# A change to a kernel

A Trainium2 kernel in Tile. Each change is traced through the code before it is run; then its result is given, and at the end why.

## The inputs

From the reference program:

~~~python
D_MODEL = 1024
BATCH = 1
SEQ = 256
DEPTH = 1
D_MIX = D_MODEL
GDN_WIDTH = D_MIX // 2
GDN_HEAD_DIM = 128
GDN_HEADS = GDN_WIDTH // GDN_HEAD_DIM
GDN_CHUNK = 64
LRU_WIDTH = D_MIX - GDN_WIDTH
LRU_BLOCKS = 8
LRU_BLOCK_DIM = LRU_WIDTH // LRU_BLOCKS
LRU_C = 8.0
CONV_WIDTH = 4
D_FF = 4 * D_MODEL
EPS = 1e-6
SPLIT_SIZES = (3 * GDN_WIDTH, GDN_WIDTH, GDN_HEADS, GDN_HEADS, LRU_WIDTH, LRU_WIDTH)
IN_COLS = sum(SPLIT_SIZES)
SPLIT_IDX = tuple(int(i) for i in np.cumsum(SPLIT_SIZES)[:-1])
DEPTH_2 = 2
CHUNK = 64
N_META = 16
SB_HEADS = 8
SB_HEAD_DIM = 64
SB_WIDTH = SB_HEADS * SB_HEAD_DIM
CONV_CH = D_MODEL // 2
CONV_K = 31
D_FF_2 = 2816
Q_BLOCK = 128
NORM_EPS = 1e-6
LN_EPS = 1e-5
IN_SIZES = [SB_WIDTH, SB_WIDTH, SB_WIDTH, CONV_CH, CONV_CH, D_MODEL, D_MODEL]
IN_SPLITS = [int(s) for s in np.cumsum(IN_SIZES)[:-1]]
IN_WIDTH = int(sum(IN_SIZES))
_drawn_inputs = setup_inputs
def setup_inputs(seed=0):
    out = dict(first_inputs(seed))
    for name, value in second_inputs(seed + 1).items():
        if name != "x":
            out[name + "_2"] = value
    return out
def setup_inputs(seed=0):
    import zlib
    import numpy as np
    out = dict(_drawn_inputs(seed))
    spreads = {}
    factors = {'norm_mix_w': 2.929,
     'gdn_norm_w': 5.903,
     'lru_conv_b': 7.718,
     'lru_gate_a_b': 64.0,
     'lru_gate_x_b': 64.0,
     'norm_mlp_w': 7.998,
     'conv_b_2': 3.571,
     'conv_ln_b_2': 6.682}
    for name, (base, spread) in spreads.items():
        noise = np.random.default_rng([zlib.crc32(name.encode()), seed]).standard_normal(out[name].shape)
        drawn = base * np.exp(spread * noise) if base else spread * noise
        out[name] = __import__('jax').numpy.asarray(drawn.astype(out[name].dtype))
    for name, factor in factors.items():
        out[name] = (out[name] * factor).astype(out[name].dtype)
    return out
~~~

## The kernel

This version passes the check below. Parts that the changes do not touch are left out, as marked.

~~~python
from contextlib import ExitStack
import concourse.bass as bass
import concourse.tile as tile
from concourse import mybir
from concourse._compat import with_exitstack
F32 = mybir.dt.float32
F32R = mybir.dt.float32r
BF16 = mybir.dt.bfloat16
I32 = mybir.dt.int32
AF = mybir.ActivationFunctionType
ALU = mybir.AluOpType
PSUM = bass.MemoryType.PSUM
NM = 16
T1 = 256
T2 = T1 + NM
KD = 8
FF1 = 32
FF2 = 22
CHUNK_COLS = 2048
MIX1 = 17100
MIX2 = 16200
XW = 320
SKEW = ((64, 0), (0, 32))
HSKEW = {"ff1": (56, 32), (0, 0): (56, 16), (1, 0): (56, 32), (0, 1): (56, 48), (1, 1): (56, 16)}
LEAD = 3
MINLEAD = 2
RAW = 3
TMPS = 9
FILL = 0.5
MARGIN = 0.0
AHEAD = 0.5
POOLED = [(("a", "b", "q", "k", "v", "gc", "gs"), 4), (("ys", "o2"), 2), (("yc", ), 1), (("o1b",), 2), (("K", "Q"), 8)]
LIMIT1 = 1.5
PAIRED = ("o2", "gate", "ff1")
PCUT = 6
LIMIT0 = 5.0
ORDER1 = [(c, t) for c in "kqxgvz" for t in range(4)]
def plan():
    jobs = []
    def add(kind, name, layer, col, ncol, kts):
        jobs.append((kind, name, layer, col, ncol, kts))
    full = [list(range(8))]
    def add_pair(*both):
        for ks in (list(range(PCUT)), list(range(PCUT, 8))):
            for tile_ in both:
                add(*tile_, 128, [ks])
    col0 = {"q": 0, "k": 512, "v": 1024, "z": 1536, "x": 2056, "g": 2568}
    for c, t in ORDER1:
        add(c.upper(), "w_in", 0, col0[c] + 128 * t, 128, full)
    for part in ("o1a", [4, 5, 6, 7]), ("o1b", [0, 1, 2, 3]):
        for m in range(8):
            add(part[0], "w_out", 0, 128 * m, 128, [part[1]])
    if "ff1" in PAIRED:
        add_pair(("ff1", "w_ff1", 0, 0), ("ff1", "w_ff1", 0, 128))
    for m in range(2 * ("ff1" in PAIRED), 32):
        add("ff1", "w_ff1", 0, 128 * m, 128, full)
    for m in range(8):
        add("ff2", "w_ff2", 0, 128 * m, 128, [list(range(8 * i, 8 * i + 8)) for i in range(4)])
    d22 = [list(range(0, 8)), list(range(8, 15)), list(range(15, 22))]
    half = [list(range(4))]
    for layer in range(2):
        if "gate" in PAIRED:
            add_pair(("gate", "ffn1_w_gate_2", layer, 0), ("up", "ffn1_w_up_2", layer, 0))
        for m in range("gate" in PAIRED, FF2):
            add("gate", "ffn1_w_gate_2", layer, 128 * m, 128, full)
            add("up", "ffn1_w_up_2", layer, 128 * m, 128, full)
# ... lines 67 to 88 left out
        if "gate" in PAIRED:
            add_pair(("gate", "ffn2_w_gate_2", layer, 0), ("up", "ffn2_w_up_2", layer, 0))
        for m in range("gate" in PAIRED, FF2):
            add("gate", "ffn2_w_gate_2", layer, 128 * m, 128, full)
            add("up", "ffn2_w_up_2", layer, 128 * m, 128, full)
# ... lines 94 to 114 left out
CST = {}
_n = 0
for _name, _w in (
# ... lines 118 to 120 left out
    + [(f"{n}.{l}", w) for l in range(2) for n, w in (
        ("ffn1_norm_2", 8), ("mix_norm_2", 8), ("ffn2_norm_2", 8), ("conv_w_2", 124), ("conv_b_2", 4),
        ("conv_ln_g_2", 4), ("conv_ln_b_2", 4))]
):
    CST[_name] = (_n, _w)
    _n += _w
NCST = _n
NMASK = 10
NLEV = 5
class Arena:
    def __init__(self, pool, size):
        self.ap = pool.tile([128, size], F32, name="arena")
        self.free_list = [(0, size)]
        self.top = 0
# ... lines 135 to 150 left out
    def fits(self, *dims):
        n = 1
        for d in dims:
            n *= d
        return any(s >= -(-n // 8) * 8 for _, s in self.free_list)
    def put(self, o, n):
        self.free_list.append((o, n))
        self.free_list.sort()
        merged = []
        for o, s in self.free_list:
            if merged and merged[-1][0] + merged[-1][1] == o:
                merged[-1] = (merged[-1][0], merged[-1][1] + s)
            else:
                merged.append((o, s))
        self.free_list = merged
class Block:
    def __init__(self, arena, o, n, dims):
        self.arena, self.o, self.n, self.dims = arena, o, n, dims
        size = 1
        for d in dims:
            size *= d
        ap = arena.ap[:, o:o + size]
        names = ["a", "b", "c", "d"][: len(dims)]
        if len(dims) > 1:
            ap = ap.rearrange(f"p ({' '.join(names)}) -> p {' '.join(names)}", **dict(zip(names, dims)))
        self.f = ap
    def done(self):
        self.arena.put(self.o, self.n)
LAT = 0.2
DEP = 0.13
class Flow:
    def __init__(self, gen=None):
        self.gen, self.t, self.eng, self.state = gen, 0.0, None, "P"
class Event:
    def __init__(self):
        self.t = None
# ... lines 187 to 196 left out
):
# ... lines 198 to 200 left out
    const = ctx.enter_context(tc.tile_pool(name="const", bufs=1))
    rawp = ctx.enter_context(tc.tile_pool(name="raw", bufs=RAW))
    whp = ctx.enter_context(tc.tile_pool(name="wh", bufs=LEAD + 2))
    wlp = ctx.enter_context(tc.tile_pool(name="wl", bufs=LEAD + 1))
    small = ctx.enter_context(tc.tile_pool(name="small", bufs=2))
    tmp = ctx.enter_context(tc.tile_pool(name="tmp", bufs=1))
    psum = ctx.enter_context(tc.tile_pool(name="psum", bufs=1, space=PSUM))
# ... lines 208 to 210 left out
    def op(eng, cost):
        f = cur[0]
        start = max(clk[eng], f.t + (LAT if f.eng != eng else DEP if eng == "V" else 0.0))
        clk[eng] = f.t = start + cost
        f.eng = eng
    def size(ap):
        n = 1
        for d in ap.shape[1:]:
            n *= d
        return n
    def in_psum(ap):
        return ap.tensor.name.startswith("bank")
    table = [False]
    def act(out, in_, func, scale=1.0, bias=None, accum=None):
        kw = {}
# ... lines 226 to 236 left out
    def cp(out, in_, scale=1.0):
        act(out, in_, AF.Copy, scale=scale)
    def tt(out, a, b, fn):
        nc.vector.tensor_tensor(out=out, in0=a, in1=b, op=fn)
        op("V", 0.07 + 0.00104 * size(out))
    def ts(out, a, s1, op0, s2=None, op1=None):
        if op1 is None:
            nc.vector.tensor_scalar(out=out, in0=a, scalar1=s1, scalar2=None, op0=op0)
        else:
            nc.vector.tensor_scalar(out=out, in0=a, scalar1=s1, scalar2=s2, op0=op0, op1=op1)
        op("V", 0.07 + 0.0006 * size(out))
    def stt(out, a, s, b, op0, op1):
        nc.vector.scalar_tensor_tensor(out=out, in0=a, scalar=s, in1=b, op0=op0, op1=op1)
        op("V", (0.07 if isinstance(s, float) else 0.13) + 0.00104 * size(out))
    def vcopy(out, a):
        nc.vector.tensor_copy(out=out, in_=a)
        op("V", 0.07 + 0.00104 * size(out))
    def recip(a):
        nc.vector.reciprocal(out=a, in_=a)
        op("V", 0.07 + 0.00104 * size(a))
    def pt(out, a, b, fn):
        nc.gpsimd.tensor_tensor(out=out, in0=a, in1=b, op=fn)
        op("G", 0.14 + 0.00215 * size(out))
    def scan(out, a, b, initial, op0, op1):
        nc.vector.tensor_tensor_scan(out=out, data0=a, data1=b, initial=initial, op0=op0, op1=op1)
        op("V", 0.07 + 0.00104 * size(out))
    def mm(out, lhsT, rhs, start=True, stop=True):
        nc.tensor.matmul(out, lhsT, rhs, start=start, stop=stop)
        op("P", (4 * max(size(lhsT), size(rhs)) if rhs.dtype == F32 else size(lhsT)) / 2400)
    def tr(out, in_, identity):
        nc.tensor.transpose(out, in_, identity)
        op("P", 2 * size(out) / 2400)
    MUL, ADD, SUB = ALU.mult, ALU.add, ALU.subtract
    free_banks = [psum.tile([128, 512], F32, name=f"bank{i}") for i in range(8)]
    def give(b):
        free_banks.append(b)
    flows = []
    def start_flow(gen, rank=0, limit=None):
        f = Flow(gen)
        f.limit = limit
        f.t, f.eng, f.rank = main.t, "P", rank
        flows.append(f)
        flows.sort(key=lambda f: f.rank)
        return f
    def hop(f):
        cur[0] = f
        try:
            f.state = next(f.gen)
        except StopIteration:
            flows.remove(f)
        cur[0] = main
    def ready(f):
        if f.state == "W":
            return True
        if f.limit is not None and clk["V"] > clk["P"] + f.limit:
            return False
        if f.state == "P":
            return f.t + LAT + MARGIN <= clk["P"]
        if f.state == "F":
            return clk["V"] <= clk["P"] + FILL
        return f.t <= max(clk["P"], clk["V"])
    def wait(*events):
        f = cur[0]
        for ev in events:
            while ev.t is None:
                yield "W"
            f.t = max(f.t, ev.t)
        yield "P"
    def note(ev):
        ev.t = cur[0].t
    def take(n=1):
        while len(free_banks) < n:
            yield "W"
    free_tmps = [tmp.tile([128, T2 + 8], F32, name=f"tmp{i}") for i in range(TMPS)]
    def slot():
        while not free_tmps:
            yield "W"
        return free_tmps.pop(0)
    def tick():
        for f in list(flows):
            if f in flows and ready(f):
                filler = f.state == "F"
                hop(f)
                if filler and f in flows:
                    flows.remove(f)
                    flows.append(f)
                    flows.sort(key=lambda f: f.rank)
        while st["split"] < min(st["unit"] + LEAD + 1, len(units)) and clk["V"] < clk["P"] + AHEAD:
            emit_split(st["split"])
    def force(cond):
        n = 0
        while not cond():
            n += 1
            assert n < 5000, "no flow can go on"
            for f in [f for f in flows if f.state == "W"]:
                if f in flows and f.state == "W":
                    hop(f)
            if cond():
                break
            c = [f for f in flows if f.state != "W"]
            if c:
                hop(min(c, key=lambda f: f.t))
    H = const.tile([128, KD, T2], F32, name="H")
    C = const.tile([128, NCST], F32, name="C")
    M = const.tile([128, 2, 128], F32, name="M")
    phase = ExitStack()
    pool1 = phase.enter_context(tc.tile_pool(name="mix1", bufs=1))
    LG = pool1.tile([128, 8, 128], F32, name="LG")
    LM = pool1.tile([128, NLEV, 128], F32, name="LM")
    arena = Arena(pool1, MIX1)
    ones = const.tile([128, 128], F32, name="ones")
    eps = const.tile([128, 1], F32, name="eps")
    mean512 = const.tile([128, 128], F32, name="mean512")
    onesrow = const.tile([128, T2], F32, name="onesrow")
    acc1 = const.tile([128, T2], F32, name="acc1")
    acc2 = const.tile([128, T2], F32, name="acc2")
    R = const.tile([128, T2], F32, name="R")
    R2 = const.tile([128, T2], F32, name="R2")
    R5 = const.tile([128, T2], F32, name="R5")
    RC = const.tile([128, 3], F32, name="RC")
    RP = const.tile([128, 3], F32, name="RP")
    RM = const.tile([128, 3], F32, name="RM")
    ident = M[:, 0]
    tri = M[:, 1]
    def cv(name, i=None):
        o, w = CST[name]
        return C[:, o:o + w] if i is None else C[:, o + i:o + i + 1]
# ... lines 364 to 367 left out
    def emit_dma(c):
        while st["dma"] <= min(c, len(chunks) - 1):
            i = st["dma"]
            off, cols = chunks[i]
            t = rawp.tile([128, CHUNK_COLS], F32, tag="raw", name="raw")
            nc.sync.dma_start(
                out=t[:, 0:cols], in_=wpack[off:off + 128 * cols].rearrange("(p c) -> p c", p=128)
            )
            raw[i] = t
            clk["D"] = max(clk["D"], done_t.get(i - RAW, 0.0)) + 0.00142 * cols
            raw_t[i] = clk["D"] + 2.0
            st["dma"] += 1
# ... lines 380 to 383 left out
    def emit_high(u):
        while st["high"] <= min(u, len(units) - 1):
# ... lines 386 to 389 left out
            h = whp.tile([128, 1024], F32R, tag="wh", name="wh")
# ... lines 391 to 398 left out
    def emit_split(u):
        while st["split"] <= min(u, len(units) - 1):
# ... lines 401 to 404 left out
            lo = wlp.tile([128, 1024], F32R, tag="wl", name="wl")
# ... lines 406 to 415 left out
            st["split"] += 1
            if i + 1 < len(units) and units[i + 1][2] != c:
                raw.pop(c)
                emit_dma(c + RAW - 1)
    job_no = [0]
    pairs = {}
    def job(kind, x, n, o=0, bank_=None, last=True, start=None):
# ... lines 423 to 426 left out
        if bank_ is None:
            if len(free_banks) < 3:
                force(lambda: len(free_banks) >= 3)
            bank_ = free_banks.pop(0)
        acc = bank_[:, 0:n]
# ... lines 432 to 434 left out
        for u in mine:
# ... lines 436 to 439 left out
            for i, k in enumerate(units[u][1]):
                if x.ev[k].t is None:
                    force(lambda: x.ev[k].t is not None)
                clk["P"] = max(clk["P"], x.ev[k].t + LAT)
                s = slice(128 * i, 128 * i + 128)
                xh, xl = x.hi(k, o, n), x.lo(k, o, n)
                nc.tensor.matmul(acc, h[:, s], xh, start=first and done == 0, stop=False)
                nc.tensor.matmul(acc, h[:, s], xl, start=False, stop=False)
                nc.tensor.matmul(acc, lo[:, s], xh, start=False, stop=last and done == total - 1)
                done += 1
                clk["P"] += 3 * n / 2400 + 0.007
# ... lines 451 to 453 left out
    def pair(kinds, x, n, o=0):
        banks = [job(kind, x, n, o, last=False) for kind in kinds]
        for kind, b in zip(kinds, banks):
            job(kind, x, n, o, bank_=b)
        return banks
    def split_scaled(src, g, hi, lo):
        act(hi, src, AF.Identity, scale=g)
        yield "V"
        stt(lo, src, g, hi.bitcast(F32), MUL, SUB)
    def split(src, hi, lo):
        cp(hi, src)
        yield "V"
        tt(lo, src, hi.bitcast(F32), SUB)
    def now(gen):
        for _ in gen:
            pass
    def rsqrt(s, n):
        y = small.tile([128, 16], F32, tag="rs_y", name="rs_y")[:, 0:n]
        t = small.tile([128, 16], F32, tag="rs_t", name="rs_t")[:, 0:n]
        ts(y.bitcast(I32), s.bitcast(I32), -0.5, MUL, float(0x5F3759DF), ADD)
        ts(s, s, -0.5, MUL)
        for i in range(3):
            tt(t, y, y, MUL)
            tt(t, t, s, MUL)
            stt(s if i == 2 else y, t, 1.5, y, ADD, MUL)
    def sumsq(src, acc, first, add=tt):
        n = src.shape[-1]
        if first:
            act(acc, src, AF.Square)
        else:
            t = yield from slot()
            act(t[:, 0:n], src, AF.Square)
            yield "V"
            add(acc, acc, t[:, 0:n], ADD)
            free_tmps.append(t)
    def starts(n):
        return (0, 128) if n == 256 else (0, NM, NM + 128)
    def tok_sums(acc, n):
        b = free_banks.pop(0)
        acc = acc if isinstance(acc, list) else [acc]
        for i, o in enumerate(starts(n)):
            for j, a in enumerate(acc):
                mm(b[:, i:i + 1], a[:, o:o + 128], ones[:, 0:1], j == 0, j == len(acc) - 1)
        return b, b[:, 0:len(starts(n))]
    def to_rows(r, n, out=None):
        b = free_banks.pop(0)
        for i, o in enumerate(starts(n)):
            e = min(128, (*starts(n), n)[i + 1] - o)
            mm(b[:, o:o + e], r[0:e, i:i + 1].to_broadcast([e, 128]), ident[0:e, 0:e])
        if out is None:
            return b
        cp(out, b[:, 0:n])
        give(b)
    def norm_rows(acc, n, inv, eps, out, src, ev, r=None):
        nb = len(starts(n))
        yield from wait(*src)
        yield from take()
        b, ps = tok_sums(acc, n)
        if r is None:
            r = small.tile([128, 16], F32, tag="nr", name="nr")[:, 0:nb]
        ts(r, ps, inv, MUL, eps, ADD)
        give(b)
        rsqrt(r, nb)
        yield "P"
        yield from take()
        to_rows(r, n, out)
        note(ev)
    def root_norm(accs, n, r):
        b, ps = tok_sums(accs, n)
        nb = len(starts(n))
        s = small.tile([128, 16], F32, tag="rn_s", name="rn_s")[:, 0:nb]
        y = small.tile([128, 16], F32, tag="rn_y", name="rn_y")[:, 0:nb]
        t = small.tile([128, 16], F32, tag="rn_t", name="rn_t")[:, 0:nb]
        act(y, ps, AF.Sqrt, scale=1.0 / 1024, bias=eps)
        ts(s, ps, -0.5 / 1024, MUL, -0.5e-6, ADD)
        give(b)
        recip(y)
        tt(t, y, y, MUL)
        tt(t, t, s, MUL)
        stt(r, t, 1.5, y, ADD, MUL)
    class XS:
        def __init__(self, n, k=KD, pool=None, name=None, place=None, first=0, pad=(0, 0)):
            w = -(-n // 64) * 64
            if pool is not None:
                self.place = None
                both = []
                for i in range(2):
                    t = pool.tile([128, k * w + pad[i]], F32R, name=f"{name}{i}")
                    both.append(t[:, pad[i]:])
            else:
                self.place = place or places.pop(0)
                both = [p[:, first * w:(first + k) * w] for p in self.place]
            self.h, self.l = [a.rearrange("p (a b) -> p a b", a=k)[:, :, 0:n] for a in both]
            self.n = n
            self.ev = [Event() for _ in range(k)]
        def hi(self, k, o=0, n=None):
            return self.h[:, k, o:o + n if n else self.n]
        def lo(self, k, o=0, n=None):
            return self.l[:, k, o:o + n if n else self.n]
        def done(self):
            if self.place:
                places.append(self.place)
    places = []
    for i in range(2):
        both = [const.tile([128, SKEW[i][j] + KD * XW], F32R, name=f"x{i}{j}") for j in range(2)]
        places.append(tuple(b[:, a:] for a, b in zip(SKEW[i], both)))
    const.tile([128, 32], F32, name="gap")
    def X(k):
        return H[:, k, NM:T2]
    warm = const.tile([128, 1], F32, name="warm")
    nc.gpsimd.memset(ones, 1.0)
    nc.gpsimd.memset(eps, 1e-6)
    emit_dma(0)
    nc.scalar.dma_start(out=C, in_=cst)
    nc.sync.dma_start(out=H[:, 0:2], in_=xt[:, 0:2])
    nc.scalar.dma_start(out=H[:, 2:4], in_=xt[:, 2:4])
    act(warm, ones[:, 0:1], AF.Sqrt)
    nc.sync.dma_start(out=H[:, 4:8], in_=xt[:, 4:8])
    cm3 = cm.rearrange("p (a b) -> p a b", a=NMASK)
    emit_dma(1)
    nc.scalar.dma_start(out=M, in_=cm3[:, 0:2])
    emit_dma(2)
    clk.update(P=6.5, A=4.1, V=6.2, G=5.6, D=12.0)
    raw_t.update({0: 3.9, 1: 9.2, 2: 12.1})
    xa = XS(T1)
    CQ, CK, CV = arena.get(4, T1), arena.get(4, T1), arena.get(4, T1)
    SZ = arena.get(4, T1)
    SQ = [arena.get(4, T1) for _ in range(2)]
    wb = const.tile([128, 8, 16], F32R, name="wb")
    rc = const.tile([128, 2], F32, name="rc")
    hrc = const.tile([128, 2], F32, name="hrc")
    def squares():
        yield "P"
        for k in range(4):
            act(SQ[1].f[:, k], X(4 + k), AF.Square)
        cur[0].t, cur[0].eng = 0.0, "P"
        for k in range(4):
# ... lines 591 to 605 left out
    def first_norm():
        for k in range(KD):
            cur[0].t = 5.5 if k < 4 else 7.7
            now(split_scaled(X(k), cv("norm_mix_w", k), xa.hi(k), xa.lo(k)))
            note(xa.ev[k])
            if k < KD - 1:
                yield "W"
    ev_r1, ev_rc = Event(), Event()
# ... lines 614 to 618 left out
    emit_split(0)
    for _ in range(KD - 2):
        hop(f)
    hop(sq_flow)
    hop(sq_flow)
    ba = cv("w_ba").rearrange("p (a b) -> p a b", a=8)
    cp(wb[:, :, 0:8], ba)
    tt(wb[:, :, 8:16], ba, wb[:, :, 0:8].bitcast(F32), SUB)
    XR, GL = arena.get(4, T1), arena.get(4, T1)
    mx = XS(T1)
    ev_k, ev_q, ev_v, ev_z, ev_x, ev_g = ([Event() for _ in range(4)] for _ in range(6))
    ev_sqk = [Event() for _ in range(8)]
    def room(*dims):
        while not arena.fits(*dims):
            yield "W"
        return arena.get(*dims)
    def conv4(b, wname, t, out, state, bias=None):
# ... lines 636 to 641 left out
        if bias is None:
            act(out, p[:, 5:5 + T1], AF.Copy, scale=cv(wname, 4 * t))
        else:
            act(out, p[:, 5:5 + T1], AF.Identity, scale=cv(wname, 4 * t), bias=bias)
        for k in range(1, 4):
            yield state
            stt(out, p[:, 5 + k:5 + k + T1], cv(wname, 4 * t + k), out, MUL, ADD)
        pb.done()
    def twice_silu(out, x):
        th = yield from slot()
        act(th[:, 0:T1], x, AF.Tanh, scale=0.5)
        yield "V"
        stt(out, th[:, 0:T1], 1.0, x, ADD, MUL)
        free_tmps.append(th)
    def do_qkv(b, t):
        dst = (CQ, CK, CV)[t // 4].f[:, t % 4]
        yield from conv4(b, "gdn_conv_w", t, dst, "V" if t < 8 else "F")
        if t < 8:
            yield from twice_silu(dst, dst)
            pt(SQ[t // 4].f[:, t % 4], dst, dst, MUL)
            note(ev_sqk[t])
        else:
            yield from twice_silu(dst, dst)
        note((ev_q, ev_k, ev_v)[t // 4][t % 4])
    def do_z(b, t):
        yield from wait(ev_r1)
        z = yield from slot()
        tt(z[:, 0:T1], b[:, 0:T1], R[:, 0:T1], MUL)
        give(b)
        yield from twice_silu(SZ.f[:, t], z[:, 0:T1])
        free_tmps.append(z)
        note(ev_z[t])
    def do_lx(b, t):
        yield from conv4(b, "lru_conv_w", t, XR.f[:, t], "F", cv("lru_conv_b", t))
        note(ev_x[t])
    def do_lg(b, t):
# ... lines 678 to 690 left out
    sp12 = const.tile([128, 12], F32, name="sp12")
    nA = const.tile([128, 4], F32, name="nA")
    n4 = const.tile([128, 4], F32, name="n4")
    n8 = const.tile([128, 4], F32, name="n8")
    p4 = const.tile([128, 4], F32, name="p4")
    hb = const.tile([128, 8], F32, name="hb")
    hw = const.tile([128, 1], F32, name="hw")
    beta = const.tile([128, 8], F32, name="beta")
    hbeta = const.tile([128, 8], F32, name="hbeta")
    G = const.tile([128, 8], F32, name="G")
    gcn = const.tile([128, 8], F32, name="gcn")
    egc = const.tile([128, 8], F32, name="egc")
    egl = const.tile([128, 4], F32, name="egl")
    edec = const.tile([128, 4], F32, name="edec")
    s16 = const.tile([128, 16], F32, name="s16")
    bk = const.tile([128, 8], F32, name="bk")
    fx = const.tile([128, 2, 4], F32, name="fx")
    fq = const.tile([128, 8], F32, name="fq")
    fq2 = const.tile([128, 8], F32, name="fq2")
    sso = const.tile([128, 8], F32, name="sso")
    ev_sp, ev_fk, ev_dec = Event(), Event(), [Event(), Event()]
    DT = [arena.get(4, 128) for _ in range(2)]
    def bc(ap, n=128):
        return ap.unsqueeze(2).to_broadcast([128, ap.shape[1], n])
    def by_head(out, a, f):
        for h in range(4):
            act(out[:, h], a[:, h], AF.Copy, scale=f[:, h:h + 1])
    def bh(ap):
        return ap.unsqueeze(1).to_broadcast([128, 4, 128])
    def v4(b):
        return b.rearrange("p (a b) -> p a b", a=4)
    def hs(h):
        return slice(128 * h, 128 * h + 128)
    def decays():
        x12 = small.tile([128, 12], F32, tag="x12", name="x12")
        e = small.tile([128, 12], F32, tag="e12", name="e12")
        d = small.tile([128, 12], F32, tag="d12", name="d12")
        s2 = small.tile([128, 12], F32, tag="s12", name="s12")
# ... lines 729 to 731 left out
        for c in range(2):
            for k in range(KD):
                mm(b[:, 16 * c:16 * c + 16], xa.hi(k)[:, hs(c)], wb[:, k], k == 0, False)
                mm(b[:, 16 * c:16 * c + 8], xa.lo(k)[:, hs(c)], wb[:, k, 0:8], False, k == KD - 1)
        yield from wait(ev_rc)
        b2 = b[:, 0:32].rearrange("p (a b c) -> p a b c", a=2, b=2)
        ba2 = small.tile([128, 2, 8], F32, tag="ba2", name="ba2")
# ... lines 739 to 742 left out
        for c in range(2):
            stt(x12[:, 4 * c:4 * c + 4], b[:, 8 * c + 4:8 * c + 8], rc[:, c:c + 1], cv("gdn_dt_bias"), MUL, ADD)
            act(beta[:, 4 * c:4 * c + 4], b[:, 8 * c:8 * c + 4], AF.Tanh, scale=hrc[:, c:c + 1])
        ts(x12[:, 8:12], cv("lru_a_param"), -1.0, MUL)
        stt(e, x12, -1.0, x12, MUL, ALU.min)
        act(e, e, AF.Exp)
        act(nA, cv("gdn_A_log"), AF.Exp)
        ts(beta, beta, 0.5, MUL, 0.5, ADD)
        ts(nA, nA, -1.0, MUL)
# ... lines 752 to 764 left out
        tt(G.rearrange("p (a b) -> p a b", a=2), sp12[:, 0:8].rearrange("p (a b) -> p a b", a=2),
           nA.unsqueeze(1).to_broadcast([128, 2, 4]), MUL)
        for c in range(2):
            pt(DT[c].f, bh(tri), bc(G[:, 4 * c:4 * c + 4]), MUL)
# ... lines 769 to 807 left out
    junk = const.tile([128, 128], F32, name="junk")
    zero = const.tile([1, 512], BF16, name="zero")
    nc.gpsimd.memset(zero, 0.0)
    def sums(i):
        yield from wait(*ev_sqk[4 - 4 * i:8 - 4 * i])
        yield from take()
        b = free_banks.pop(0)
        for c in range(2):
            for h in range(4):
                mm(b[:, 4 * c + h:4 * c + h + 1], SQ[1 - i].f[:, h, hs(c)], ones[:, 0:1])
        s = s16[:, 8 * i:8 * i + 8]
        ts(s, b[:, 0:8], 4e-6, ADD)
        give(b)
        SQ[1 - i].done()
        rsqrt(s, 8)
# ... lines 823 to 838 left out
    def used():
        users[0] -= 1
        if not users[0]:
            CK.done()
            CQ.done()
    for c in range(2):
        def release(c=c, left=[2]):
            left[0] -= 1
            if not left[0]:
                DT[c].done()
        gd["dt", c] = release
    def sides(c):
        sc = slice(4 * c, 4 * c + 4)
        def flip(src):
            yield from take()
            b = free_banks.pop(0)
            for h in range(4):
                tr(b[:, hs(h)], src(h), ident)
            return b
        def scaled(src, f, name):
            b = yield from flip(src)
            gd[name, c] = yield from room(4, 128)
            by_head(gd[name, c].f, v4(b), f)
            give(b)
# ... lines 863 to 879 left out
        QKT = gd["QKT", c] = yield from room(4, 128)
# ... lines 881 to 886 left out
    def chunk(c):
# ... lines 888 to 907 left out
        AT = yield from room(4, 128)
        T = yield from room(4, 128)
        TT = yield from room(4, 128)
# ... lines 911 to 929 left out
        NL = yield from room(4, 128)
# ... lines 931 to 954 left out
        for w in (32, 64):
# ... lines 956 to 961 left out
            for h in range(4):
                for lo, hi in zip(lows, highs):
                    mm(bv[hi, h, lo], AT.f[lo, h, hi], T.f[lo, h, lo])
            for lo, hi in zip(lows, highs):
                cp(M1.f[hi, :, lo], bv[hi, :, lo], -1.0)
            give(b)
# ... lines 968 to 971 left out
            for h in range(4):
                for lo, hi in zip(lows, highs):
                    mm(bw[lo, h, hi], M1.f[hi, h, lo], TT.f[hi, h, hi])
            if w < 64:
                for h in range(4):
                    for lo, hi in zip(lows, highs):
                        mm(bv[hi, h, lo], TT.f[hi, h, hi], M1.f[hi, h, lo])
            for lo, hi in zip(lows, highs):
                cp(TT.f[lo, :, hi], bw[lo, :, hi])
                if w < 64:
# ... lines 982 to 988 left out
        U = yield from room(4, 128)
        if c == 0:
# ... lines 991 to 993 left out
            for h in range(4):
                mm(b[:, hs(h)], TT.f[:, h], Vb.f[:, h])
            cp(U.f, v4(b))
            give(b)
# ... lines 998 to 1000 left out
            for h in range(4):
                mm(b[:, hs(h)], kx.f[:, h], U.f[:, h])
            S = gd["S"] = yield from room(4, 128)
            cp(S.f, v4(b))
# ... lines 1005 to 1007 left out
            for h in range(4):
                mm(bo[:, hs(h)], QKT.f[:, h], U.f[:, h])
        else:
            yield "P"
            yield from take()
            b = free_banks.pop(0)
            for h in range(4):
                mm(b[:, hs(h)], kx.f[:, h], TT.f[:, h])
            wn = yield from room(4, 128)
            cp(wn.f, v4(b), -1.0)
# ... lines 1018 to 1022 left out
            S = gd["S"]
            for h in range(4):
                mm(b[:, hs(h)], TT.f[:, h], Vb.f[:, h], stop=False)
                mm(b[:, hs(h)], wn.f[:, h], S.f[:, h], start=False)
            cp(U.f, v4(b))
            give(b)
# ... lines 1029 to 1032 left out
            for h in range(4):
                mm(bo[:, hs(h)], gd["QeT"].f[:, h], S.f[:, h], stop=False)
                mm(bo[:, hs(h)], QKT.f[:, h], U.f[:, h], start=False)
            S.done()
            gd["QeT"].done()
# ... lines 1038 to 1052 left out
        on = yield from room(4, 128)
# ... lines 1054 to 1060 left out
        for h in range(4):
            tr(b[:, hs(h)], on.f[:, h], ident)
        stt(on.f, v4(b), hw, SZ.f[:, :, hs(c)], MUL, MUL)
        give(b)
# ... lines 1065 to 1070 left out
    def lru():
        yield from wait(ev_sp, *ev_x)
        LA = yield from room(4, T1)
        LQ = yield from room(4, T1)
        for t in range(4):
# ... lines 1076 to 1078 left out
            for g in range(2):
                mm(b[:, 256 * g:256 * g + 256], LG[:, 4 * g + t], XR.f[:, t])
            tas, tis = (yield from slot()), (yield from slot())
            ta, ti = tas[:, 0:T1], tis[:, 0:T1]
# ... lines 1083 to 1120 left out
    xa.done()
    xb = XS(T1, place=xa.place)
    places.remove(xa.place)
    ev_sq2, ev_r2 = Event(), Event()
    def residual(b, m, x, g, sums, ev, o=0, scale=None, add=tt, free=True, bank=None):
# ... lines 1126 to 1135 left out
        if x is not None:
            yield from split_scaled(H[:, m, T2 - x.n:], g, x.hi(m), x.lo(m))
            note(x.ev[m])
        if x is None and m == KD - 1:
            act(acc2[:, 0:T1], H[:, m, NM:T2], AF.Square)
        else:
            yield from sumsq(H[:, m, T2 - sums.shape[-1]:], sums, m == 0, add)
        if x is None:
            act(hm, hm, AF.Copy, scale=cv("final_norm_2", m))
        if m == KD - 1:
            note(ev)
    held = []
    for m in range(0, KD, 2):
        if len(free_banks) < 3:
            force(lambda: len(free_banks) >= 3)
        b = free_banks.pop(0)
        mm(b, zero[:, 0:128], zero, stop=False)
        for i in range(2):
            job("o1a", mx, T1, bank_=b[:, 256 * i:256 * i + 256], last=False)
        held.append(b)
    for m in range(0, KD, 2):
        b = held[m // 2]
        job("o1b", mx, T1, bank_=b, last=False)
        job("o1b", mx, T1, bank_=b[:, 256:512])
        start_flow(residual(b, m, xb, cv("norm_mlp_w", m), acc1[:, 0:T1], ev_sq2, o=NM, add=pt, free=False))
        start_flow(residual(b[:, 256:512], m + 1, xb, cv("norm_mlp_w", m + 1), acc1[:, 0:T1], ev_sq2, o=NM, add=pt, bank=b))
        if m == 0:
            force(lambda: not [f for f in flows if f.gen.__name__ in ("chunk", "lru", "decays", "factors", "sides")])
    mx.done()
    phase.close()
    start_flow(norm_rows(acc1[:, 0:T1], T1, 1.0 / 1024, 1e-6, R[:, 0:T1], [ev_sq2], ev_r2))
    phase = ExitStack()
    hid = XS(T1, FF1, phase.enter_context(tc.tile_pool(name="ff1", bufs=1)), "hid", pad=HSKEW["ff1"])
    def do_ff1(b, m):
        us = yield from slot()
        u = us[:, 0:T1]
        ts(u, b[:, 0:T1], 0.0, ALU.max)
        give(b)
        act(u, u, AF.Square)
        yield from split(u, hid.hi(m), hid.lo(m))
        free_tmps.append(us)
        note(hid.ev[m])
    if "ff1" in PAIRED:
        pairs["ff1"] = pair(("ff1", "ff1"), xb, T1)
    for m in range(FF1):
        start_flow(do_ff1(pairs["ff1"].pop(0) if m < 2 and "ff1" in PAIRED else job("ff1", xb, T1), m))
    force(lambda: ev_r2.t is not None)
    tt(R2[:, 0:T1], R[:, 0:T1], R[:, 0:T1], MUL)
    xb.done()
    xc = XS(T2)
    gw = const.tile([128, 8], F32, name="gw")
    def meta_part():
        tt(gw, cv("ffn1_norm_2.0"), cv("final_norm_w"), MUL)
        for k in range(KD):
            yield from split_scaled(H[:, k, 0:NM], cv("ffn1_norm_2.0", k), xc.h[:, k, 0:NM], xc.l[:, k, 0:NM])
            yield from sumsq(H[:, k, 0:NM], acc2[:, 0:NM], k == 0)
            yield "V"
        nc.gpsimd.memset(acc1[:, 0:NM], 0.0)
        note(ev_meta)
    ev_meta, ev_sq3, ev_r3 = Event(), Event(), Event()
    start_flow(meta_part())
    def do_ff2(b, m):
        t = yield from slot()
# ... lines 1199 to 1205 left out
        yield from sumsq(X(m), acc1[:, NM:T2], m == 0)
        ts(X(m), X(m), cv("final_norm_w", m), MUL)
        yield from sumsq(X(m), acc2[:, NM:T2], m == 0)
        if m == KD - 1:
            note(ev_sq3)
    for m in range(KD):
        start_flow(do_ff2(job("ff2", hid, T1), m))
    def norm_two():
        yield from wait(ev_sq3)
        yield from take(2)
        b1, p1 = tok_sums(acc1, T2)
        b2, p2 = tok_sums(acc2, T2)
        r1 = small.tile([128, 16], F32, tag="nr", name="r1")[:, 0:3]
        ts(r1, p1, 1.0 / 1024, MUL, 1e-6, ADD)
        give(b1)
        rsqrt(r1, 3)
        nc.vector.memset(r1[0:NM, 0:1], 1.0)
        r2 = small.tile([128, 16], F32, tag="nr", name="r2")[:, 0:3]
        tt(r2, r1, r1, MUL)
        stt(r2, p2, 1.0 / 1024, r2, MUL, MUL)
        give(b2)
        ts(r2, r2, 1e-6, ADD)
        rsqrt(r2, 3)
        tt(r2, r2, r1, MUL)
        yield "P"
        yield from take()
        to_rows(r2, T2, R)
        note(ev_r3)
        yield "P"
        yield from take()
        to_rows(r1, T2, R2)
        for k in range(KD):
            tt(X(k), X(k), R2[:, NM:T2], MUL)
            yield "V"
        note(ev_h)
    ev_h = Event()
    start_flow(norm_two(), 1)
    ff1_phase = phase
    def swiglu(x, ev_r, o, n, next_g, old_phase, skew, final=False):
        old_phase.close()
        phase = ExitStack()
        hid = XS(n, FF2, phase.enter_context(tc.tile_pool(name="ff2", bufs=1)), "hid", pad=HSKEW[skew])
        first = T2 - x.n
        def half(ev):
            yield from wait(ev_r)
            ts(R5[:, 0:n], R[:, 0:n], 0.5, MUL)
            note(ev)
        def evac(ga, ua, m):
            yield from wait(ev_r)
            gs, hs_ = (yield from slot()), (yield from slot())
            g, h = gs[:, 0:n], hs_[:, 0:n]
            tt(g, ga[:, 0:n], R[:, 0:n], MUL)
            give(ga)
            act(g, g, AF.Silu)
            yield "V"
            tt(h, g, ua[:, 0:n], MUL)
            give(ua)
            free_tmps.append(gs)
            yield from split(h, hid.hi(m), hid.lo(m))
            free_tmps.append(hs_)
            note(hid.ev[m])
        ev5 = Event()
        start_flow(half(ev5))
        for m in range(FF2):
            if m == 0 and "gate" in PAIRED:
                ga, ua = pair(("gate", "up"), x, n, o - first)
            else:
                ga = job("gate", x, n, o - first)
                ua = job("up", x, n, o - first)
            start_flow(evac(ga, ua, m))
        x.done()
        nx = None if final else XS(T2)
        ev_sq = Event()
        force(lambda: ev5.t is not None and (final or ev_h.t is not None))
        for m in range(KD):
            b = job("down", hid, n)
            if final and m == KD // 2:
                act(warm, ones[:, 0:1], AF.Sqrt)
            start_flow(
                residual(b, m, nx, None if final else next_g(m), acc1[:, 0:n], ev_sq, o, R5[:, 0:n])
            )
        return nx, ev_sq, phase
    def mixer(x, ev_r, layer, next_g, old_phase):
        o = NM * layer
        n = T2 - o
        blocks = ([] if layer else [(0, NM)]) + [(NM, 128), (NM + 128, 128)]
        sblocks = [(0, NM), (NM, 128), (NM + 128, 128)]
        old_phase.close()
        phase = ExitStack()
        pool = phase.enter_context(tc.tile_pool(name="mix2", bufs=1))
        arena = Arena(pool, MIX2)
        KT, VT = arena.get(4, T2), arena.get(4, T2)
        QZ = [arena.get(4, n) for _ in range(2)]
        U = arena.get(4, T2 + 32)
        Y = arena.get(4, T2)
        SG, SC = arena.get(KD, n), arena.get(KD, n)
        VZ = arena.get(3, 4, 192)
        AM = [arena.get(n) for _ in range(2)]
# ... lines 1304 to 1306 left out
        nc.gpsimd.memset(VZ.f, 0.0)
        second = places.pop(0)
        CO = XS(n, 4, place=second)
        YS = XS(n, 4, place=second, first=4)
        PB = {}
# ... lines 1312 to 1318 left out
        def rows_mul(out, b, oo, ev=None):
            yield from wait(ev_r)
            tt(out, b[:, 0:T2 - oo], R[:, oo:T2], MUL)
            give(b)
            if ev is not None:
                note(ev)
        def keep_q(t, b, ev):
            for i in range(2):
                p = slice(64 * i, 64 * i + 64)
                cp(QZ[i].f[p, t], b[p, 0:n])
            give(b)
            note(ev)
            yield "V"
        def keep(out, b, ev):
            cp(out, b[:, 0:out.shape[-1]])
            give(b)
            note(ev)
            yield "V"
        def do_ab(ab, bb, t):
            yield from wait(ev_r)
            zs, as_ = (yield from slot()), (yield from slot())
            z, a = zs[:, 0:T2], as_[:, 0:T2]
            yield from rows_mul(z, bb, 0)
            act(z, z, AF.Sigmoid)
            yield from rows_mul(a, ab, 0)
            yield "V"
            tt(U.f[:, t, 32:], a, z, MUL)
            free_tmps.extend((zs, as_))
            note(ev_u[t])
        def do_g(b, dst, m, ev):
            yield from wait(ev_r)
            z = yield from slot()
            yield from rows_mul(z[:, 0:n], b, o)
            act(dst.f[:, m], z[:, 0:n], AF.Sigmoid)
            free_tmps.append(z)
            note(ev)
        def conv(lane):
            w, bname = f"conv_w_2.{layer}", f"conv_b_2.{layer}"
            for t in (lane, lane + 2):
# ... lines 1358 to 1360 left out
                y = b[:, 0:n]
                act(y, U.f[:, t, 2 + o:2 + o + n], AF.Identity, scale=cv(w, 31 * t), bias=cv(bname, t))
                yield "V"
                for k in range(1, 31):
                    dst = Y.f[:, t, 0:n] if k == 30 else y
                    stt(dst, U.f[:, t, 2 + o + k:2 + o + k + n], cv(w, 31 * t + k), y, MUL, ADD)
                    yield "F"
                give(b)
                note(ev_y[t])
        def layer_norm():
# ... lines 1371 to 1373 left out
            for t in range(4):
                mm(b[:, 0:n], mean512, Y.f[:, t, 0:n], t == 0, t == 3)
            sq = []
            for t in range(4):
# ... lines 1378 to 1389 left out
            for t in range(4):
                y = Y.f[:, t, 0:n]
                tt(y, y, R2[:, 0:n], MUL)
                act(y, y, AF.Silu, scale=cv(f"conv_ln_g_2.{layer}", t), bias=cv(f"conv_ln_b_2.{layer}", t))
                cp(CO.hi(t), y)
            for t in range(4):
# ... lines 1396 to 1399 left out
        def values():
            yield from wait(ev_r, *ev_v)
            for i, (s0, sn) in enumerate(sblocks):
                yield from take()
                b = free_banks.pop(0)
                for t in range(4):
                    tr(b[0:sn, hs(t)], VT.f[:, t, s0:s0 + sn], ident)
                for par in range(2):
                    p = slice(64 * par, 64 * par + 64)
                    act(VZ.f[0:sn, i, :, 128 * par:128 * par + 64], v4(b[0:sn])[:, :, p], AF.Copy, scale=RC[0:sn, i:i + 1])
                give(b)
# ... lines 1411 to 1413 left out
        def before(a, fill):
            nc.gpsimd.affine_select(
                out=a, in_=a, pattern=[[-1, a.shape[-1]]], compare_op=ALU.is_gt, fill=fill, base=0,
                channel_multiplier=1,
            )
            op("G", 0.15 + 0.001 * a.shape[-1])
        def head(hp, par):
            yield from wait(ev_q[hp], ev_k[hp])
            if hp == 0 and par == 0:
                ts(RP, RC, 0.125, MUL)
                ts(RM, RC, -0.125, MUL)
# ... lines 1425 to 1427 left out
            for t0, tn in blocks:
                S = t0 + tn
                mm(b[:, col:col + S], QZ[par].f[:, hp, t0 - o:t0 - o + 128], KT.f[:, hp, 0:S])
                col += S
            for _ in blocks:
                keeps.append((yield from slot()))
            col = 0
            for i, (t0, tn) in enumerate(blocks):
                S = t0 + tn
# ... lines 1437 to 1446 left out
            for i, (t0, tn) in enumerate(blocks):
                S = t0 + tn
# ... lines 1449 to 1458 left out
            for bi, (t0, tn) in enumerate(blocks):
                for si, (s0, sn) in enumerate(sblocks):
                    if s0 >= t0 + tn:
                        continue
                    if si == 0:
# ... lines 1464 to 1466 left out
                    else:
                        dst = b1[0:sn, 288:288 + tn]
                    tr(dst, As[bi].f[0:tn, s0:s0 + sn], ident[0:tn, 0:tn])
            cp(AM[par].f[0:NM], b1[0:NM, 0:n])
            cp(at_b.f, b1[:, 288:416])
# ... lines 1472 to 1481 left out
            V = VZ.f[:, :, hp, 64 * par:64 * par + 128]
            e = n - 256
            mm(py[:, 0:n], V[:, 0], AM[par].f, pairs[hp][1] == 0, False)
            mm(py[:, e:n], V[:, 1], at[:, 0:256], False, False)
            mm(py[:, e + 128:n], V[:, 2], at_b.f, False, pairs[hp][1] == 1)
            at_b.done()
            free_tmps.append(at)
# ... lines 1489 to 1494 left out
        def heads(par):
            for hp in range(4):
                yield from head(hp, par)
# ... lines 1498 to 1515 left out
        for i, (dst, kind) in enumerate(((SC, "gc"), (SG, "gs"))):
            for m in range(KD):
                start_flow(do_g(job(kind, x, n, o), dst, m, ev_gates[8 * i + m]))
        x.done()
        def do_ys(b, m):
            yield from wait(ev_gates[8 + m])
            tt(SG.f[:, m], SG.f[:, m], b[:, 0:n], MUL)
            give(b)
            note(ev_ys[m])
        def do_yc(b, m):
            yield from wait(ev_gates[m], ev_ys[m])
            tt(SC.f[:, m], SC.f[:, m], b[:, 0:n], MUL)
            give(b)
            tt(SC.f[:, m], SC.f[:, m], SG.f[:, m], ADD)
            yield from split(SC.f[:, m], mo.hi(m), mo.lo(m))
            note(mo.ev[m])
        ev_ys = [Event() for _ in range(KD)]
        for m in range(KD):
            start_flow(do_ys(job("ys", YS, n), m))
        mo = XS(n)
        for m in range(KD):
            start_flow(do_yc(job("yc", CO, n), m))
        places.append(second)
        nx = XS(n)
        ev_sq = Event()
        if "o2" in PAIRED:
            pairs["o2"] = pair(("o2", "o2"), mo, n)
        for m in range(KD):
            b = pairs["o2"].pop(0) if m < 2 and "o2" in PAIRED else job("o2", mo, n)
            start_flow(residual(b, m, nx, next_g(m), acc1[:, 0:n], ev_sq, o, add=pt))
        mo.done()
        return nx, ev_sq, phase
    def norm_of(n, ev_sq):
        ev = Event()
        start_flow(norm_rows(acc1[:, 0:n], n, 1.0 / 1024, 1e-6, R[:, 0:n], [ev_sq], ev, RC[:, 0:len(starts(n))]))
        return ev
    x, ph, ev_r = xc, ff1_phase, ev_r3
    for layer in range(2):
        o = NM * layer
        n = T2 - o
        x, ev_sq, ph = swiglu(x, ev_r, 0, T2, lambda m: cv(f"mix_norm_2.{layer}", m), ph, (0, layer))
        x, ev_sq, ph = mixer(x, norm_of(T2, ev_sq), layer, lambda m: cv(f"ffn2_norm_2.{layer}", m), ph)
        x, ev_sq, ph = swiglu(x, norm_of(n, ev_sq), o, n, lambda m: cv("ffn1_norm_2.1", m), ph, (1, layer), final=layer == 1)
        if layer == 0:
            ev_r = norm_of(n, ev_sq)
    force(lambda: not flows)
    root_norm([acc1[:, 0:T1], acc2[:, 0:T1]], T1, RC[:, 0:2])
    rows = to_rows(RC[:, 0:2], T1)[:, 0:T1]
    for i, (m, e) in enumerate(((0, 1), (1, 3), (3, 5), (5, 7), (7, 8))):
        for k in range(m, e):
            tt(X(k), X(k), rows, MUL)
        (nc.sync if i % 2 else nc.scalar).dma_start(out=out[:, m:e], in_=H[:, m:e, NM:T2])
    ph.close()
def _pack(inputs):
    import numpy as np
    units, chunks, job_units, size = layout()
    jobs = plan()
    w = np.zeros(size, np.float32)
    arrays = {n: np.asarray(inputs[n]) for n in {j[1] for j in jobs}}
    for j, ks, c, o in units:
        _, name, layer, col, ncol, _ = jobs[j]
        off, cols = chunks[c]
        dst = w[off:off + 128 * cols].reshape(128, cols)[:, o:o + 128 * len(ks)].reshape(128, len(ks), 128)
        src = arrays[name][layer]
        for i, k in enumerate(ks):
            dst[:, i, 0:ncol] = src[128 * k:128 * k + 128, col:col + ncol]
    return w
def _vectors(inputs):
    import numpy as np
    c = np.zeros((128, NCST), np.float32)
    def put(name, a):
        o, w = CST[name]
        c[:, o:o + w] = a
    def cols(a):
        return np.asarray(a).reshape(-1, 128).T
    def taps(a):
        a = np.asarray(a)
        return a.reshape(a.shape[0], -1, 128).transpose(2, 1, 0).reshape(128, -1)
# ... lines 1594 to 1602 left out
    for l in range(2):
        for n in ("ffn1_norm_2", "mix_norm_2", "ffn2_norm_2", "conv_b_2", "conv_ln_g_2", "conv_ln_b_2"):
            put(f"{n}.{l}", cols(np.asarray(inputs[n])[l]))
        put(f"conv_w_2.{l}", taps(np.asarray(inputs["conv_w_2"])[l]))
    return c
def _constants():
    import numpy as np
    m = np.zeros((128, NMASK, 128), np.float32)
    i = np.arange(128)
    src, dst = i[:, None], i[None, :]
    m[:, 0] = src == dst
    m[:, 1] = src <= dst
    m[:, 2] = np.where(dst >= src, -1e30, 0.0)
    for lev in range(7):
        b = 1 << lev
        m[:, 3 + lev] = -1.0 * ((src // (2 * b) == dst // (2 * b)) & (src // b % 2 == 0) & (dst // b % 2 == 1))
    return m.reshape(128, -1)
def host_arrays(inputs):
    import numpy as np
    x = np.concatenate([np.asarray(inputs["meta_2"]), np.asarray(inputs["x"])[0]], axis=0)
    xt = np.ascontiguousarray(x.T.reshape(8, 128, T2).transpose(1, 0, 2))
    lg = np.zeros((128, 8, 128), np.float32)
    for g, n in enumerate(("lru_gate_a_w", "lru_gate_x_w")):
        a = np.asarray(inputs[n])[0]
        for b in range(8):
            p = 64 * (b % 2)
            lg[p:p + 64, 4 * g + b // 2, p:p + 64] = a[b]
    return {"w": _pack(inputs), "xt": xt, "cst": _vectors(inputs), "lgw": lg.reshape(128, -1), "cm": _constants()}
def kernel(**inputs):
# ... lines 1632 to 1635 left out
    from concourse.bass_utils import run_bass_kernel_spmd as _run
    nc = _bacc.Bacc("TRN2", target_bir_lowering=False, num_devices=1)
    arrays, args = {}, []
    for name, a in host_arrays(inputs).items():
        arrays[f"in_{name}_dram"] = a
        args.append(nc.dram_tensor(f"in_{name}_dram", a.shape, _mybir.dt.from_np(a.dtype), kind="ExternalInput").ap())
    args.append(nc.dram_tensor("out_0_dram", (128, 8, T1), _mybir.dt.float32, kind="ExternalOutput").ap())
# ... lines 1643 to 1649 left out
~~~

## The check

Each version is built for the chip and then run in the instruction-level simulator with its race detector on. The run must end, and the outputs must be finite and agree with the reference within bounds. A version can fail by a data race, a semaphore race, a deadlock, NaN or inf, wrong values, a read of memory that it has not written, or a refusal by the build. The simulator fills memory that was never written with NaN and refuses most reads of bytes that still belong to an earlier tile. Tile gives a tile its slot at its first write; tiles of one tag take their slots in the order in which the code first writes them, while other ready work may be reordered; a deadlock over slots is found when the kernel is built. The race detector takes semaphore waits and drains, with what follows from them, as order. Queue order serves between TensorE's matmuls and transposes, except in the row-tile case below; on another engine it does not order a compute instruction's write after an earlier compute instruction's read, whatever the distance. It also counts as data races, when nothing orders them, two engines on one PSUM bank and 32-partition quadrant, reads included; two matmuls from different row tiles of one tiling mode into one bank and quadrant; and two Pool instructions in which different Q7 cores both read or both write the same 16 partitions, the cores being counted from each operand's start partition. A wait on an engine's compute instruction covers its earlier compute instructions. Most reads of SBUF or PSUM bytes last written under another tensor's name are refused, padding included.

## Change 1, to the kernel above

~~~diff
--- before.py
+++ after.py
@@ -20,8 +20,6 @@
 MIX1 = 17100
 MIX2 = 16200
 XW = 320
-SKEW = ((64, 0), (0, 32))
-HSKEW = {"ff1": (56, 32), (0, 0): (56, 16), (1, 0): (56, 32), (0, 1): (56, 48), (1, 1): (56, 16)}
 LEAD = 3
 MINLEAD = 2
 RAW = 3
@@ -499,7 +497,10 @@
         b = free_banks.pop(0)
         for i, o in enumerate(starts(n)):
             e = min(128, (*starts(n), n)[i + 1] - o)
-            mm(b[:, o:o + e], r[0:e, i:i + 1].to_broadcast([e, 128]), ident[0:e, 0:e])
+            w = e // 2 if n == T1 and o + e == n else e
+            for s in range(0, e, w):
+                p = slice(s, s + w)
+                mm(b[:, o + s:o + s + w], r[p, i:i + 1].to_broadcast([w, 128]), ident[p, p])
         if out is None:
             return b
         cp(out, b[:, 0:n])
@@ -555,9 +556,9 @@
                 places.append(self.place)
     places = []
     for i in range(2):
-        both = [const.tile([128, SKEW[i][j] + KD * XW], F32R, name=f"x{i}{j}") for j in range(2)]
-        places.append(tuple(b[:, a:] for a, b in zip(SKEW[i], both)))
-    const.tile([128, 32], F32, name="gap")
+        if i == 0:
+            const.tile([128, 64], F32, name="gap")
+        places.append(tuple(const.tile([128, KD * XW], F32R, name=f"x{i}{j}") for j in range(2)))
     def X(k):
         return H[:, k, NM:T2]
     warm = const.tile([128, 1], F32, name="warm")
@@ -1165,7 +1166,7 @@
     phase.close()
     start_flow(norm_rows(acc1[:, 0:T1], T1, 1.0 / 1024, 1e-6, R[:, 0:T1], [ev_sq2], ev_r2))
     phase = ExitStack()
-    hid = XS(T1, FF1, phase.enter_context(tc.tile_pool(name="ff1", bufs=1)), "hid", pad=HSKEW["ff1"])
+    hid = XS(T1, FF1, phase.enter_context(tc.tile_pool(name="ff1", bufs=1)), "hid", pad=(56, 0))
     def do_ff1(b, m):
         us = yield from slot()
         u = us[:, 0:T1]
@@ -1241,10 +1242,10 @@
     ev_h = Event()
     start_flow(norm_two(), 1)
     ff1_phase = phase
-    def swiglu(x, ev_r, o, n, next_g, old_phase, skew, final=False):
+    def swiglu(x, ev_r, o, n, next_g, old_phase, final=False):
         old_phase.close()
         phase = ExitStack()
-        hid = XS(n, FF2, phase.enter_context(tc.tile_pool(name="ff2", bufs=1)), "hid", pad=HSKEW[skew])
+        hid = XS(n, FF2, phase.enter_context(tc.tile_pool(name="ff2", bufs=1)), "hid", pad=(56, 0))
         first = T2 - x.n
         def half(ev):
             yield from wait(ev_r)
@@ -1553,9 +1554,9 @@
     for layer in range(2):
         o = NM * layer
         n = T2 - o
-        x, ev_sq, ph = swiglu(x, ev_r, 0, T2, lambda m: cv(f"mix_norm_2.{layer}", m), ph, (0, layer))
+        x, ev_sq, ph = swiglu(x, ev_r, 0, T2, lambda m: cv(f"mix_norm_2.{layer}", m), ph)
         x, ev_sq, ph = mixer(x, norm_of(T2, ev_sq), layer, lambda m: cv(f"ffn2_norm_2.{layer}", m), ph)
-        x, ev_sq, ph = swiglu(x, norm_of(n, ev_sq), o, n, lambda m: cv("ffn1_norm_2.1", m), ph, (1, layer), final=layer == 1)
+        x, ev_sq, ph = swiglu(x, norm_of(n, ev_sq), o, n, lambda m: cv("ffn1_norm_2.1", m), ph, final=layer == 1)
         if layer == 0:
             ev_r = norm_of(n, ev_sq)
     force(lambda: not flows)
~~~

### Trace

1. The hunks in order.
- H1 removes `SKEW` and `HSKEW`.
- H2, `to_rows`: when `n == T1` the last token block is issued as two matmuls of width `w = e // 2`, with operands `r[p, i:i+1]` and `ident[p, p]`, into the one PSUM bank `b`.
- H3, `places`: the four F32R tiles `x{i}{j}` become `[128, KD * XW]` without a lead offset; `gap` grows from 32 to 64 columns and moves in front of them.
- H4: `hid` in pool `ff1` gets `pad=(56, 0)` in place of `(56, 32)`.
- H5: `swiglu` loses `skew`; `hid` in pool `ff2` gets `pad=(56, 0)`.
- H6: the two `swiglu` calls drop the argument.

2. H2, which printed calls have `n == T1 = 256`?
- `norm_rows(acc1[:, 0:T1], T1, ..., R[:, 0:T1], [ev_sq2], ev_r2)` after the first mixer.
- `norm_of(n, ev_sq)` inside the loop for layer 1: `o = 16`, `n = 272 - 16 = 256`.
- The final `to_rows(RC[:, 0:2], T1)`.
- The flow behind `ev_r1` is partly left out; whether it calls `to_rows` with 256 is not printed.
- `norm_two` and the other `norm_of` calls use `T2 = 272`; there `w = e`, the inner loop runs once with `p = slice(0, e)`, and the instructions equal the old ones: (o=0, e=16), (o=16, e=128), (o=144, e=128).

3. H2 by hand for `n = 256`, `starts(n) = (0, 128)`.
- i=0, o=0: `e = 128`, `o + e = 128 != 256`, `w = 128`. Matmul M0: out `b[:, 0:128]`, `r[0:128, 0:1]` broadcast to [128, 128], `ident[0:128, 0:128]`.
- i=1, o=128: `e = 128`, `o + e == n`, `w = 64`.
- s=0, M1: out `b[:, 128:192]`, lhsT `r[0:64, 1:2]` broadcast to [64, 128], rhs `ident[0:64, 0:64]`.
- s=64, M2: out `b[:, 192:256]`, lhsT `r[64:128, 1:2]` broadcast to [64, 128], rhs `ident[64:128, 64:128]`.

4. Are the values unchanged? M1 gives `out[m, j] = sum_k r[k, 1] * ident[k, j] = r[j, 1]` for j in 0..63, landing in column 128+j. M2 gives `r[64 + j, 1]` in column 192+j. Together they fill columns 128..255 with `r[0..127, 1]`, as the single matmul did. Each call uses the defaults `start=True, stop=True`; the start flag clears the bank's written-bits, not its data, and no matmul here accumulates, so columns 0..127 from M0 survive M1 and M2. All 256 columns are written before `cp(out, b[:, 0:n])`.

5. Are the operands written and legal? `r` has all 128 partitions written by `ts(r, ps, inv, MUL, eps, ADD)` and `rsqrt(r, nb)`, or by `stt(r, t, 1.5, y, ADD, MUL)` in `root_norm`. `ident = M[:, 0]` comes from the DMA `M <- cm3[:, 0:2]`. In M2 both inputs start at partition 64 and the output at partition 0. The Trainium skill, in "TensorE: Matmul & The Clock Gate", states that the tile's row follows the start partition of the two inputs and its column follows the output's start partition, at 0, 32, 64 or 96. So M1 is tile (0, 0) and M2 is tile (64, 0), both with 64 rows and 128 columns: legal positions, one tiling mode, different row tiles.

6. What do M1 and M2 share? `b = free_banks.pop(0)` is one of `psum.tile([128, 512], F32, name=f"bank{i}")`, a single 2 KiB bank. M1 writes bytes 512..767 of each partition, M2 bytes 768..1023. Both write partitions 0..127, so all four quadrants of that bank. The bytes are disjoint, the bank and quadrants are not. The Trainium skill, in "PSUM — Partial Sum Buffer", states that different row tiles may not access one PSUM bank at the same time, that software must synchronise them, and that a different address in the same bank and quadrant still collides.

7. Does anything order M1 before M2? The loop `for s in range(0, e, w)` issues them back to back on TensorE, with no `yield` and no instruction of another engine between them. M2 reads `r` and `ident`, which M1 also only reads; any wait M2 carries on the writer of `r` is a wait on VectorE work that precedes M1 and says nothing of M1's completion. The helper `op("P", ...)` only advances the Python clock. Tile gives two TensorE instructions on one bank queue order alone, and the check's rule is that queue order does not serve across row tiles, and that two matmuls from different row tiles of one tiling mode into one bank and quadrant are a data race. M1 and M2 meet that description on every schedule.

8. The passing code also has matmuls on partition slices: `mm(bv[hi, h, lo], AT.f[lo, h, hi], T.f[lo, h, lo])` in `chunk`. The lines defining `lows`, `highs`, `bv` and `bw` are left out. The printed outputs are sliced by `hi` or `lo` in the partition dimension, so each pair of the `zip` has its own output partitions, whereas M1 and M2 both write `b[:, ...]` over all 128. That loop gives no cover for step 7.

9. M0 against M1: M0 uses all 128 rows, M1 starts at row 0 with 64 rows; they differ in tiling mode and start at the same row. The finding does not need this pair.

10. H3. Old columns per partition: 4 × 2560 + 64 + 32 + gap 32 = 10368. New: 4 × 2560 + gap 64 = 10304, smaller by 256 bytes if `gap` takes space, and smaller still if it does not. `XS` slices `p[:, first * w:(first + k) * w]`: for n=272, `w = 320`, k=8 reaches 2560; for n=256, 2048; `YS` with `first=4, k=4` reaches 8 × 320 = 2560. All lie inside 2560 columns. Names `x00..x11` are kept, and writers and readers both go through `hi`/`lo` views, so they shift together. `gap` is never read.

11. H4 and H5. `pool.tile([128, k * w + pad[i]])` followed by `t[:, pad[i]:]`: with `pad[1] = 0` the view is the whole tile, 32 × 256 = 8192 columns for `ff1`, 22 × 320 = 7040 or 22 × 256 = 5632 for `ff2`. Each shrinks by 16 to 48 columns. Every `hid.lo(m)` is written by `split(...)` before `note(hid.ev[m])`, and `job` forces `x.ev[k]` before tracing its matmuls.

12. H1 and H6. The printed uses of `SKEW`, `HSKEW` and `skew` are all among the replaced lines, and both calls match `swiglu(x, ev_r, o, n, next_g, old_phase, final=False)` with six positional arguments.

13. Weighing. The layout hunks shrink SBUF use and keep views consistent. The split in `to_rows` is numerically exact and its operands sit at legal partitions, so the build is expected to accept it. The one fault is the unordered pair M1, M2 on one bank from row tiles 0 and 64, certain on every schedule and reached at the latest in the `norm_rows` call behind `ev_r2`. The forecast is a data race reported as a PSUM bank conflict.

Verdict before the run: it fails with a data race (chance of passing: 7 in 100).

### Result

The version failed with a data race.

~~~text
PsumBankConflict: PSUM bank conflict (core 0): PE WRITE(bank5_83) and the earlier PE WRITE(bank5_83) both use PSUM bank 5, partitions 0-31, and nothing orders them: the earlier instruction is PE instruction #108 and engine PE is only synchronized with PE instructions through #35. PSUM collision: two Tensor Engine matmuls from different row tiles (stationary operands at SBUF partitions 0 and 64, tiling mode 64x128) write the same PSUM bank quadrant (partitions 0-127 and 0-127) without ordering. The PE array runs different row tiles of one tiling mode concurrently; on trn2 this is NRT error 1004 (PSUM_COLLISION) at 4 or more fp32 columns per matmul and silently wrong sums at 1-2 columns.
Prior Instruction I-364 :  PE Matmult out=[dt.float32@bank5_83_set+128:[[512, 128], [1, 64]]] in=[dt.float32@M_97_set:[[256, 64], [1, 64]], dt.float32@rc_137_set+1:[[2, 64], [0, 128]]] start_tensor_calc=True stop_tensor_calc=True tile_size=(64, 128) tile_position=(0, 0) 
Current Instruction I-365 :  PE Matmult out=[dt.float32@bank5_83_set+192:[[512, 128], [1, 64]]] in=[dt.float32@M_97_set+16448:[[256, 64], [1, 64]], dt.float32@rc_137_set+129:[[2, 64], [0, 128]]] start_tensor_calc=True stop_tensor_calc=True tile_size=(64, 128) tile_position=(64, 0)  update:S[PE_49]+=15
~~~

## Trying a fix

Steps 6 and 7 found it: #108 (I-364) is M1, I-365 is M2, at `tile_position` (0, 0) and (64, 0), both in bank 5. Operand `rc` suggests the call behind `ev_r1`. Splitting only `ident`'s columns over all `e` rows keeps two matmuls in one row tile.

~~~diff
--- before.py
+++ after.py
@@ -501,5 +501,5 @@
             for s in range(0, e, w):
                 p = slice(s, s + w)
-                mm(b[:, o + s:o + s + w], r[p, i:i + 1].to_broadcast([w, 128]), ident[p, p])
+                mm(b[:, o + s:o + s + w], r[0:e, i:i + 1].to_broadcast([e, 128]), ident[0:e, p])
         if out is None:
             return b
~~~

Both halves now start at partition 0 with 128 rows, so queue order serves. Column `s + j` of `ident[0:e, p]` selects `r[s + j, i]`, so the values hold; with `w = e` the call equals the old one. Output widths and the clock cost, set by 128 broadcast columns, stay as in the version that built. The remaining risk is a fault later in the run, from the moved tiles or the shifted schedule, that the early stop hid. Chance of passing: 91 in 100.

The patched version passed the check.

The run confirms that with both halves on rows 0 to 127 the race is gone, and that no later fault was hidden (the patched version was not run on a chip). The patch cures the fault and adds no wait. It gives up the 64-row contraction: each half now contracts 128 rows. The layout hunks passed only together with the patch. That the call lies behind `ev_r1` remains a guess at left-out lines.

## Why change 1 failed

The rule that decides the case comes from the Trainium skill, "PSUM — Partial Sum Buffer": different row tiles may not use one bank at the same time, and software must synchronise them. Before the change, every operand of the matmul in `to_rows` started at partition 0, so queue order was enough.

The fault is one that a chip would meet too: that page reports error 1004 from 4 fp32 columns per matmul, and these have 64 (not run on a chip).

The trace in hindsight. Steps 6 and 7 decided it, and the runs bear them out.

The message bears on step 2's open doubt: its operand `rc` is passed in none of the printed calls of `to_rows` or `norm_rows`, so a call in left-out lines likely reached the split first, which step 13's "at the latest" allowed for. Step 8 rested on the left-out `lows` and `highs`, and the verdict did not need it. The patched version keeps the layout hunks of steps 10 to 12, and it passes. The trace named no second fault, and the run found none.

To carry over. When a matmul is split along its contraction partitions, read each piece's input start partition and row count. Two matmuls of one tiling mode on different row tiles must not write the same PSUM bank and quadrant, even at disjoint columns, unless something more than queue order, such as a wait on the first, orders them.
